# A change to a kernel

A Trainium2 kernel in raw Bass. Each change is traced through the code before it is run; then its result is given, and at the end why.

## The inputs

From the reference program:

~~~python
D_MODEL = 1024
BATCH = 1
SEQ = 256
DEPTH = 2
HGRN_HEADS = 4
HGRN_DIM = 128
HGRN_WIDTH = HGRN_HEADS * HGRN_DIM
RET_HEADS = 4
RET_DIM = 128
RET_WIDTH = RET_HEADS * RET_DIM
SWA_Q_HEADS = 8
SWA_KV_HEADS = 2
SWA_DIM = 64
SWA_Q_WIDTH = SWA_Q_HEADS * SWA_DIM
SWA_KV_WIDTH = SWA_KV_HEADS * SWA_DIM
WINDOW = 128
SWA_BLOCK = 128
N_BRANCHES = 3
CHUNK = 64
ROPE_THETA = 10000.0
N_MEM = 256
X_HEADS = 4
X_DIM = D_MODEL // X_HEADS
PEER_HEADS = 8
PEER_N_KEYS = 128
PEER_N_EXPERTS = PEER_N_KEYS * PEER_N_KEYS
PEER_TOPK = 16
PEER_QDIM = 256
PEER_HALF = PEER_QDIM // 2
PEER_TOK_BLOCK = 128
EPS = 1e-6
NEG_BIG = -1e30
TINY = 1e-30
IN_SIZES = (HGRN_WIDTH,) * 4 + (RET_WIDTH,) * 4 + (SWA_Q_WIDTH, SWA_KV_WIDTH, SWA_KV_WIDTH, N_BRANCHES * D_MODEL)
IN_COLS = int(sum(IN_SIZES))
IN_SPLITS = tuple(int(c) for c in np.cumsum(IN_SIZES)[:-1])
kernel_name = 'hybrid_hgrn2_retnet_swa_peer'
_drawn_inputs = setup_inputs
def setup_inputs(seed: int = 0) -> dict:
    key = jax.random.key(seed)
    ks = jax.random.split(key, 24)
    f32 = jnp.float32
    nrm = lambda k, shape, scale: jax.random.normal(k, shape, f32) * scale
    gain = lambda k, shape: 1.0 + 0.02 * jax.random.normal(k, shape, f32)
    offset = jax.random.randint(ks[2], (BATCH, 1), 0, 4096, dtype=jnp.int32)
    positions = offset + jnp.arange(SEQ, dtype=jnp.int32)[None, :]
    return {
        'x': nrm(ks[0], (BATCH, SEQ, D_MODEL), 1.0),
        'mem': nrm(ks[1], (BATCH, N_MEM, D_MODEL), 1.0),
        'positions': positions,
        'ln_mix': gain(ks[3], (DEPTH, D_MODEL)),
        'w_in': nrm(ks[4], (DEPTH, D_MODEL, IN_COLS), D_MODEL ** -0.5),
        'lb_param': nrm(ks[5], (DEPTH, HGRN_WIDTH), 1.0),
        'hgrn_norm': gain(ks[6], (DEPTH, HGRN_WIDTH)),
        'swa_sinks': nrm(ks[7], (DEPTH, SWA_Q_HEADS), 0.5),
        'w_br_hgrn': nrm(ks[8], (DEPTH, HGRN_WIDTH, D_MODEL), HGRN_WIDTH ** -0.5),
        'w_br_ret': nrm(ks[9], (DEPTH, RET_WIDTH, D_MODEL), RET_WIDTH ** -0.5),
        'w_br_swa': nrm(ks[10], (DEPTH, SWA_Q_WIDTH, D_MODEL), SWA_Q_WIDTH ** -0.5),
        'w_out': nrm(ks[11], (DEPTH, D_MODEL, D_MODEL), D_MODEL ** -0.5),
        'ln_xq': gain(ks[12], (DEPTH, D_MODEL)),
        'ln_xkv': gain(ks[13], (DEPTH, D_MODEL)),
        'w_xq': nrm(ks[14], (DEPTH, D_MODEL, D_MODEL), D_MODEL ** -0.5),
        'w_xk': nrm(ks[15], (DEPTH, D_MODEL, D_MODEL), D_MODEL ** -0.5),
        'w_xv': nrm(ks[16], (DEPTH, D_MODEL, D_MODEL), D_MODEL ** -0.5),
        'w_xo': nrm(ks[17], (DEPTH, D_MODEL, D_MODEL), D_MODEL ** -0.5),
        'ln_ffn': gain(ks[18], (DEPTH, D_MODEL)),
        'peer_wq': nrm(ks[19], (DEPTH, D_MODEL, PEER_HEADS * PEER_QDIM), D_MODEL ** -0.5),
        'peer_keys': nrm(ks[20], (DEPTH, 2, PEER_HEADS, PEER_N_KEYS, PEER_HALF), PEER_HALF ** -0.5),
        'peer_u': nrm(ks[21], (DEPTH, PEER_N_EXPERTS, D_MODEL), D_MODEL ** -0.5),
        'peer_v': nrm(ks[22], (DEPTH, PEER_N_EXPERTS, D_MODEL), PEER_HEADS ** -0.5),
        'ln_final': gain(ks[23], (D_MODEL,)),
    }
def setup_inputs(seed=0):
    import zlib
    import numpy as np
    out = dict(_drawn_inputs(seed))
    spreads = {}
    factors = {'swa_sinks': 4.165, 'ln_xq': 3.651, 'ln_xkv': 3.042, 'ln_final': 2.904}
    for name, (base, spread) in spreads.items():
        noise = np.random.default_rng([zlib.crc32(name.encode()), seed]).standard_normal(out[name].shape)
        drawn = base * np.exp(spread * noise) if base else spread * noise
        out[name] = jnp.asarray(drawn.astype(out[name].dtype))
    for name, factor in factors.items():
        out[name] = (out[name] * factor).astype(out[name].dtype)
    return out
~~~

## The kernel

This version passes the check below. Parts that the changes do not touch are left out, as marked.

~~~python
from contextlib import ExitStack
import numpy as np
import concourse.bass as bass
from concourse import mybir
ALU = mybir.AluOpType
ACT = mybir.ActivationFunctionType
AX = mybir.AxisListType
F32 = mybir.dt.float32
F32R = mybir.dt.float32r
BF16 = mybir.dt.bfloat16
I32 = mybir.dt.int32
U32 = mybir.dt.uint32
P = 128
D = 1024
KC = D // P
T = 256
NT = T // P
# ... lines 18 to 21 left out
HEADS = 4
SWA_DIM = 64
N_MEM = 256
# ... lines 25 to 28 left out
SLOTS = 4
# ... lines 30 to 42 left out
G_RQ, G_RK, G_RV, G_RG, G_SQ, G_SKV, G_HF, G_HQ, G_HI, G_HG = range(10)
G_GATE = 10
G_BR0, G_LATE, G_BR1, G_BR2 = 15, 16, 17, 18
G_BR = (G_BR0, G_BR1, G_BR2)
G_OUT, G_XK, G_XQ, G_XV, G_XO = 19, 21, 23, 25, 27
G_WQ = 29
G_AHEAD = 33
G_MAIN = G_AHEAD + AHEAD // SLOTS
N_MAIN = (NK - AHEAD) // 2
# ... lines 52 to 62 stand in the diff
def lay_constants():
    f = np.float32
    lin = np.arange(64, dtype=f) * (f(1) / f(63))
    lin[-1] = 1
    ret = (10000.0 ** (-lin.astype(np.float64))).astype(f)
# ... lines 68 to 96 left out
def build(nc, a):
    ctx = ExitStack()
    with ctx:
# ... lines 100 to 102 left out
        def sem(name):
            if name not in sems:
                sems[name] = ctx.enter_context(nc.semaphore(name))
            return sems[name]
        x = sb("x", [P, KC, T])
        ring = sb("ring", [P, SLOTS, D])
        w_hi = sb("w_hi", [P, SLOTS, D], F32R)
        w_lo = sb("w_lo", [P, SLOTS, D], F32R)
        h_r = sb("h_r", [P, 2, KC, T], F32R)
        with nc.sbuf_tensor("o_r", [P, 6144], F32R) as o_r:
# ... lines 113 to 115 left out
        ident = sb("ident", [P, P])
# ... lines 117 to 139 left out
        def part(at, *shape, dt=F32, of=arena):
            n = int(np.prod(shape)) // (2 if dt is BF16 else 1)
            v = of[:, at:at + n]
            if of is arena and dt is not F32:
                v = v.bitcast(dt)
            if len(shape) == 1:
                return v
            names = "abcd"[:len(shape)]
            return v.rearrange(f"p ({' '.join(names)}) -> p {' '.join(names)}",
                               **{k: n for k, n in zip(names, shape)})
        rq = part(0, HEADS, T)
        rk = part(1024, HEADS, T)
        rtmp = part(2048, HEADS, T)
        st = part(3072, HEADS, 3 * P)
        rv = part(4608, NT, 512)
        rg = part(5632, HEADS, T)
        rgs = part(6656, HEADS, T)
        hf = part(7680, HEADS, T)
        hq = part(8704, HEADS, T)
# ... lines 159 to 167 stand in the diff
        cosb = part(23552, 2, T)
        sinb = part(24064, 2, T)
        ang = part(2304, T)
        red = part(2816, T)
        posi = part(2816, T, dt=I32)
        rot = part(24576, 2, P)
        rrms = rq
# ... lines 175 to 192 left out
        xv = part(18688, NT, D)
# ... lines 194 to 221 left out
        mn_r = [part(0, KC, N_MEM, of=o_r), part(2048, KC, N_MEM, of=o_r)]
# ... lines 223 to 226 left out
        hr = [h_r[:, 0], h_r[:, 1]]
        gated_r = [part(0, 2, T, of=o_r), part(512, 2, T, of=o_r)]
        bank = ctx.enter_context(nc.psum_tensor("banks", [P, 8, 512], F32))
# ... lines 230 to 245 left out
        def pview(b, banks, pattern, **k):
            return bank[:, b:b + banks, :].rearrange("p b n -> p (b n)").rearrange(pattern, **k)
        def tile_out(n):
            return bank[:, 4 + n % 2, 0:T]
# ... lines 250 to 258 left out
        def bc(ap, axis, n):
            s = list(ap.shape)
            s.insert(axis, n)
            return ap.unsqueeze(axis).to_broadcast(s)
        def loaded(eng, g, s):
            eng.wait_ge(sem(f"slot{s}_loaded"), (g + 1) * 16)
        def used(eng, g, s):
            eng.wait_ge(sem(f"slot{s}_used"), g + 2)
        block = ctx.enter_context(nc.Block())
        @block.sync
        def _(sp):
            sp.dma_start(lbp, a["lb"]).then_inc(sem("lb_loaded"), 16)
            sp.dma_start(smalls[:, :, :], a["small"]).then_inc(sem("small_loaded"), 16)
            def load(g, s):
                sp.dma_start(ring[:, s, :], a["stream"][bass.ds(g * SLOTS + s, 1)].rearrange("a p n -> (a p) n")
                             ).then_inc(sem(f"slot{s}_loaded"), 16)
# ... lines 275 to 278 left out
            for dst, src in ((freq[:, :], a["c_freq"]), (ident[:, :], a["c_ident"]), (iota_f[:, :], a["c_iota"])):
                sp.dma_start(dst, src).then_inc(sem("consts"), 16)
# ... lines 281 to 328 left out
            for n in range(2 * NT):
                sp.wait_ge(sem("final"), n + 1)
                cols = slice(n % 2 * 512, n % 2 * 512 + 512)
                sp.dma_start(a["out"][bass.ds(n // 2, 1), :, cols].rearrange("a p d -> (a p) d"), y_rows[:, n // 2, cols]
                             ).then_inc(sem("stored"), 16)
            sp.wait_ge(sem("stored"), 2 * NT * 16)
# ... lines 335 to 346 left out
        def _(pe):
# ... lines 348 to 350 left out
            pe.sem_inc(sem("spread"), 2)
            for s in range(SLOTS):
                pe.sem_inc(sem(f"slot{s}_used"), 1)
# ... lines 354 to 373 left out
            for l in range(DEPTH):
                def ev(name, n=1, per=1):
                    pe.wait_ge(sem(name), l * per + n)
                def settle():
                    pe.sem_inc(sem("pe_settled"), 1)
                def wait_tile(g, s):
                    pe.wait_ge(sem(f"low{s}"), l * GROUPS + g + 1)
                def bank_free(n):
                    pe.wait_ge(sem("bank_free"), l * TILES + n + 1)
                def all_free(n):
                    pe.wait_ge(sem("bank_free"), l * TILES + n + 2)
                def product3(out, lhs, rhs, first, last):
                    pe.matmul(out, lhs[0], rhs[0], start=first, stop=False)
                    pe.matmul(out, lhs[0], rhs[1], start=False, stop=False)
                    return pe.matmul(out, lhs[1], rhs[0], start=False, stop=last)
                def weights(s, k):
                    return [w[:, s, k * P:(k + 1) * P] for w in (w_hi, w_lo)]
                def feature_tile(g, s, n, src, norm=None, pairs=None, parts=None):
                    wait_tile(g, s)
                    bank_free(n)
                    for k in range(KC):
                        if norm is not None:
                            ev("p_ready", norm * SLOTS + k // 2 + 1, 3 * SLOTS)
                        if parts:
                            ev(parts, k + 1, KC)
                        if pairs and k % 2 == 0:
                            ev(pairs, k // 2 + 1, KC // 2)
                        m = product3(tile_out(s), weights(s, k), [v[:, k, :] for v in src], k == 0, k == KC - 1)
                    m.then_inc(sem(f"slot{s}_used"), 1)
                def wide_tile(g, s, n, src, pairs=None):
                    wait_tile(g, s)
                    bank_free(n)
                    for k in range(KC):
                        if pairs and k % 2 == 0:
                            ev(pairs, k // 2 + 1, KC // 2)
                        hi, lo = weights(s, k)
# ... lines 410 to 428 stand in the diff
                def groups(g0, count, n0, tile, src):
                    settle()
                    with pe.Fori(0, count) as i:
                        group(g0 + i, n0 + i * SLOTS, tile, src)
                settle()
                for t in range(2 * SLOTS):
                    feature_tile(G_RQ + t // SLOTS, t % SLOTS, T_RQ + t, u_r, parts=None if t else "u_ready")
# ... lines 436 to 440 left out
                for n, src in enumerate((rq, rk)):
                    for j in range(2):
                        all_free(T_RQ + (HEADS if n == 0 else HEADS + 2 * j + 2))
                        m = pe.matmul(bank[:, 2 * n + j, :], rot[:, 0, :], src[:, 2 * j:2 * j + 2, :],
                                      start=True, stop=True)
                    m.then_inc(sem("ret_rotated"), 1)
                token_group(G_RV, T_RV, hr)
                group(G_RG, T_RG, feature_tile, hr)
                ev("ret_roped")
                for hd in range(HEADS):
                    pe.matmul(bank[:, hd, 0:2 * P], rk[:, hd, 0:P], rq[:, hd, :], start=True, stop=True)
# ... lines 452 to 461 stand in the diff
                        v = values[:, :, hd * P:(hd + 1) * P]
                        pe.matmul(o[:, 0:P], v[:, 0, :], st[:, hd, 0:P], start=True, stop=True)
                        pe.matmul(o[:, P:T], v[:, 0, :], st[:, hd, P:2 * P], start=True, stop=False)
                        m = pe.matmul(o[:, P:T], v[:, 1, :], st[:, hd, 2 * P:3 * P], start=False, stop=True)
                    return m
                ev("ret_decayed")
                weighted(rv, 6).then_inc(sem("ret_summed"), 1)
                all_free(T_HF)
                for j in range(2):
# ... lines 471 to 476 stand in the diff
                for j in range(2):
                    m = pe.matmul(bank[:, j, :], ones[:, :], rtmp[:, 2 * j:2 * j + 2, :], start=True, stop=True)
                m.then_inc(sem("ret_normsum"), 1)
                group(G_HQ, T_HQ, feature_tile, hr)
                def window_scores(half):
                    p0 = half * SWA_DIM
                    for j in range(4):
                        q = wqk[p0:p0 + SWA_DIM, j, :]
                        k = wqk[p0:p0 + SWA_DIM, 4, :]
# ... lines 486 to 488 left out
                def window_turn(half):
                    ev("win_probs", half + 1, 2)
                    for j in range(4):
                        for n in range(3):
                            m = pe.transpose(bank[:, j, n * P:(n + 1) * P], wp[:, j, n * P:(n + 1) * P], ident[:, :])
                    m.then_inc(sem("win_turned"), 1)
                def window_values(half):
                    ev("win_turned_out", half + 1, 2)
                    p0 = half * SWA_DIM
                    o = pview(6, 2, "p (h t) -> p h t", h=4)
                    for j in range(4):
                        v = wv[:, :, p0:p0 + SWA_DIM]
                        pe.matmul(o[p0:p0 + SWA_DIM, j, 0:P], v[:, 0, :], wpt[:, j, 0:P], start=True, stop=True)
                        pe.matmul(o[p0:p0 + SWA_DIM, j, P:T], v[:, 0, :], wpt[:, j, P:2 * P], start=True, stop=False)
                        m = pe.matmul(o[p0:p0 + SWA_DIM, j, P:T], v[:, 1, :], wpt[:, j, 2 * P:3 * P],
# ... lines 504 to 509 stand in the diff
                if l == 0:
                    rms_sums(square, KC, sem("mem_squared"), 1, bank[:, 6, 0:T]).then_inc(sem("mem_summed"), 1)
                feature_tile(G_HG, 0, T_HG, hr)
                window_turn(0)
                for s in range(1, SLOTS):
                    feature_tile(G_HG, s, T_HG + s, hr)
# ... lines 516 to 519 left out
                group(G_GATE, T_GATE, feature_tile, hr)
                for s in (0, 1):
                    feature_tile(G_GATE + 1, s, T_GATE + 4 + s, hr)
                feature_tile(G_GATE + 1, 2, T_GATE + 6, hr)
                window_turn(1)
                feature_tile(G_GATE + 1, 3, T_GATE + 7, hr)
# ... lines 526 to 547 left out
                def branch_group(b):
                    all_free(T_BR[b])
                    ev("branch_low", (1, 3, 4)[b], 4)
                    for s in range(SLOTS):
# ... lines 552 to 557 left out
                        m.then_inc(sem(f"slot{s}_used"), 1)
# ... lines 559 to 561 left out
                weighted(hi, 6).then_inc(sem("hgrn_summed"), 1)
# ... lines 563 to 573 left out
                for s in range(SLOTS):
                    if s == 2:
                        folded_sum(l * 2)
                    wide_tile(G_XK, s, T_XK + s, wide_r)
                group(G_XK + 1, T_XK + 4, wide_tile, wide_r)
                ev("p_ready", 2 * SLOTS, 3 * SLOTS)
                groups(G_XQ, 2, T_XQ, wide_tile, h_r)
                xs = four.rearrange("p b (c m) -> p (b c) m", c=2)
                for hd in range(XH):
                    all_free(T_XQ + 2 * hd + 2)
                    for t in range(NT):
# ... lines 585 to 588 left out
                token_group(G_XV, T_XV, mn_r)
                ev("x_probs")
                xt = four.rearrange("p b (c t) -> p b c t", c=2)
                for hd in range(XH):
                    for t in range(NT):
                        for c in range(2):
                            m = pe.transpose(xt[:, hd, c, t * P:(t + 1) * P],
                                             xp[:, hd * 2 + t, c * P:(c + 1) * P], ident[:, :])
# ... lines 597 to 603 stand in the diff
                    for c in range(2):
                        m = pe.matmul(xs[:, k, :], xv[:, c, k * P:(k + 1) * P], xpt[:, k // 2, c, :],
                                      start=(c == 0), stop=(c == 1))
                    if k % 2:
                        m.then_inc(sem("x_summed"), 1)
                with pe.Fori(0, 2) as i:
                    for s in range(SLOTS):
                        wide_tile(G_XO + i, s, T_XO + i * SLOTS + s, wide_r, pairs=None if s else "xo_low")
                def key_scores(i, r):
                    pe.wait_ge(sem("bank_free"), l * TILES + T_WQ + (i * 2 + r + 1) * SLOTS + 2)
                    pe.wait_ge(sem("keys_out"), l * 4 + i * 2 + r + 1)
                    for t in range(NT):
                        for k in range(SLOTS):
                            m = pe.matmul(bank[:, 2 * r + t, k * P:(k + 1) * P],
                                          pq[:, r * SLOTS + k, t * P:(t + 1) * P],
                                          keys[:, bass.ds((i * 2 + r) * SLOTS + k, 1), :].rearrange("p a n -> p (a n)"),
# ... lines 620 to 636 left out
                def up(g, s, b, parity):
# ... lines 638 to 641 left out
                    m.then_inc(sem(f"slot{s}_used"), 1)
                def up_wide(g, s, b, parity):
                    wait_tile(g, s)
                    pe.wait_ge(sem("up_free"), l * NK + b + 1)
                    for k in range(KC):
                        hi, lo = weights(s, k)
                        pe.matmul(wide_out(parity), hi, h_r[:, :, k, :], start=(k == 0), stop=False)
                        m = pe.matmul(tile_out(parity), lo, hr[0][:, k, :], start=False, stop=(k == KC - 1))
                    m.then_inc(sem(f"slot{s}_used"), 1)
# ... lines 651 to 690 left out
                def down(g, s, n, parity):
                    wait_tile(g, s)
                    pe.wait_ge(sem("gated"), l * NK + n + 1)
                    for t in range(NT):
# ... lines 695 to 699 left out
                        m.then_inc(sem(f"slot{s}_used") if t else sem("down_half"), 1)
# ... lines 701 to 720 left out
        def _(act):
            def high_part(g, s):
                loaded(act, g, s)
                act.activation(w_hi[:, s, :], ring[:, s, :], ACT.Copy).then_inc(sem(f"high{s}"), 1)
            act.sem_inc(sem("bank_free"), 2)
            act.sem_inc(sem("up_free"), 2)
            act.sem_inc(sem("keys_out"), 2)
            act.sem_inc(sem("keys_read"), 2)
            act.sem_inc(sem("spread_free"), 2)
            for parity in range(2):
                act.sem_inc(sem(f"gates_kept{parity}"), 16)
# ... lines 732 to 737 left out
            def unscaled_high(b, gain):
                for k in (2 * b, 2 * b + 1):
                    act.activation(u_r[0][:, k, :], x[:, k, :], ACT.Copy, scale=gain[:, k:k + 1]).then_inc(sem("u_high"), 1)
# ... lines 741 to 754 left out
            for l in range(DEPTH):
                def ev(name, n=1, per=1):
                    act.wait_ge(sem(name), l * per + n)
                def copied(n):
                    act.wait_ge(sem("bank_free"), l * TILES + n + 2)
                def split_next(g, s):
                    used(act, l * GROUPS + g, s)
                    high_part(l * GROUPS + g + 1, s)
                def parts(src, dst, made, at, per, done):
                    ev(made, at, per)
                    act.activation(dst, src, ACT.Copy).then_inc(sem(done), 1)
                def pair_high(n, b):
                    parts(pair_of(b), hr[0][:, 2 * b:2 * b + 2, :], "p_made", n * SLOTS + b + 1, 3 * SLOTS, "p_high")
                for dst, src in ((posi, a["pos"].partition_broadcast(P).rearrange("p a t -> p (a t)")), (rot, a["c_rot"])):
                    act.dma_start(dst, src).then_inc(sem("rope_tables"), 16)
                split_next(-1, 3)
                take_root(l * 3, 0)
                for t in range(2 * SLOTS):
# ... lines 773 to 775 left out
                    if t == SLOTS:
                        for dst, src in ((decay, a["c_decay"]), (level_mask, a["c_level"]), (window, a["c_window"])):
                            act.dma_start(dst, src).then_inc(sem("tables"), 16)
                        act.dma_start(mem, a["mem"]).then_inc(sem("mem_loaded"), 16)
                def evac(g, s, dst):
                    used(act, l * GROUPS + g, s)
                    act.activation(dst, tile_out(s).rearrange("p (a t) -> p a t", a=dst.shape[1]), ACT.Copy
                                   ).then_inc(sem("bank_free"), 1)
                    high_part(l * GROUPS + g + 1, s)
                def evac_low(g, s, dst):
                    used(act, l * GROUPS + g, s)
                    act.activation(dst, wide_out(s)[:, 1:2, :], ACT.Copy).then_inc(sem("low_out"), 1)
                    high_part(l * GROUPS + g + 1, s)
                def evac_group(g, out, n0=0):
                    for s in range(SLOTS):
                        evac(g, s, out(n0 + s))
                def evac_groups(g0, count, out):
                    with act.Fori(0, count) as i:
                        evac_group(g0 + i, out, i * SLOTS)
                def pass_group(g):
                    for s in range(SLOTS):
# ... lines 797 to 833 stand in the diff
                               scale=1.0 / P).then_inc(sem("ret_rooted"), 1)
                evac_group(G_HQ, by_feature(hq))
                def window_exp(half, heads=range(4)):
                    ev("win_max", half + 1, 2)
                    for j in heads:
                        for t, (c0, c1) in enumerate(((0, P), (P, 3 * P))):
# ... lines 840 to 844 left out
                def window_turned(half):
                    ev("win_turned", half + 1, 2)
                    act.activation(wpt, bank[:, 0:4, 0:3 * P], ACT.Copy).then_inc(sem("win_turned_out"), 1)
                def window_out(half):
                    ev("win_summed", half + 1, 2)
                    p0 = half * SWA_DIM
                    act.activation(branch_r[0][p0:p0 + SWA_DIM, 1, :, :],
                                   pview(6, 2, "p (h t) -> p h t", h=4)[p0:p0 + SWA_DIM], ACT.Copy
                                   ).then_inc(sem("branch_high"), 1)
                if l == 0:
# ... lines 855 to 867 stand in the diff
                                   ).then_inc(sem("hgrn_sig"), 1)
                if l == 0:
                    act.wait_ge(sem("mem_summed"), 1)
                    act.activation(minv[:, :], bank[:, 6, 0:T], ACT.Sqrt, bias=eps[:, :], scale=1.0 / D
                                   ).then_inc(sem("mem_rooted"), 1)
                window_turned(0)
                evac_group(G_HG, by_feature(hg))
# ... lines 875 to 909 left out
                act.activation(hgs, hg, ACT.Sigmoid).then_inc(sem("hgrn_sig"), 1)
# ... lines 911 to 932 left out
                def square_of(k, n):
                    act.wait_ge(sem("bank_free"), l * TILES + n + k + 3)
                    act.activation(square[:, k, :] if k else fold, x[:, k, :], ACT.Square).then_inc(sem("squared"), 1)
                for k in range(KC):
# ... lines 937 to 940 left out
                    square_of(k, T_OUT)
                evac_low(G_XK, 0, by_feature(kT)(0))
                evac_low(G_XK, 1, by_feature(kT)(1))
                take_root(l * 3 + 1)
                evac_low(G_XK, 2, by_feature(kT)(2))
                for b in range(SLOTS):
                    pair_high(1, b)
                    if b == 0:
                        evac_low(G_XK, 3, by_feature(kT)(3))
                    if b == 2:
                        evac_low(G_XK + 1, 0, by_feature(kT)(4))
                act.dma_start(keys, a["keys"][bass.ds(l, 1)].rearrange("a p g n -> (a p) g n")
                              ).then_inc(sem("keys_loaded"), 16)
                for s in range(1, SLOTS):
                    evac_low(G_XK + 1, s, by_feature(kT)(SLOTS + s))
                with act.Fori(0, 2) as i:
                    for s in range(SLOTS):
                        evac_low(G_XQ + i, s, by_feature(xq)(i * SLOTS + s))
                ev("x_max")
# ... lines 960 to 980 stand in the diff
                    for s in range(SLOTS):
                        split_next(G_XO + i, s)
                        k = i * SLOTS + s
                        act.wait_ge(sem("bank_free"), l * TILES + T_XO + k + 3)
                        act.activation(v_r[0][:, k, :], x[:, k, :], ACT.Copy, scale=small[:, gains["ffn"] + k:gains["ffn"] + k + 1]
                                       ).then_inc(sem("v_high"), 1)
                        square_of(k, T_XO)
                take_root(l * 3 + 2)
                for b in range(SLOTS):
                    split_next(G_WQ, b)
                    pair_high(2, b)
                def scores_out(i, r):
                    act.wait_ge(sem("keys_scored"), l * 4 + i * 2 + r + 1)
                    act.wait_ge(sem("keys_read"), l * 4 + i * 2 + r + 1)
                    act.activation(kscore[:, r], bank[:, 2 * r:2 * r + 2, :].rearrange("p t (k n) -> p t k n", k=SLOTS),
                                   ACT.Copy).then_inc(sem("keys_out"), 1)
                for i in range(2):
                    if i:
                        evac(G_WQ + 2, 0, by_feature(pq)(0))
# ... lines 1000 to 1007 left out
                def gelu(g, s, parity, slot):
                    used(act, l * GROUPS + g, s)
                    act.activation(actv[:, slot, :] if isinstance(slot, int) else
                                   actv[:, bass.ds(slot, 1), :].rearrange("p a t -> p (a t)"),
                                   tile_out(parity), ACT.Gelu).then_inc(sem("up_free"), 1)
# ... lines 1013 to 1057 left out
                def up_low(i, r):
                    used(act, l * GROUPS + G_MAIN + i, 2 * r)
                    act.activation(low_half[:, r, :], wide_out(r)[:, 1, :], ACT.Copy).then_inc(sem("up_low"), 1)
                    high_part(l * GROUPS + G_MAIN + i + 1, 2 * r)
                def gelu_whole(n, r):
                    act.wait_ge(sem("up_whole"), l * (NK - AHEAD) + n + 1)
                    act.activation(actv[:, TURN + n, :] if isinstance(n, int) else
                                   actv[:, bass.ds(TURN + n, 1), :].rearrange("p a t -> p (a t)"),
                                   tile_out(r), ACT.Gelu).then_inc(sem("up_free"), 1)
# ... lines 1067 to 1122 left out
        def _(dve):
            chained = [0]
            def link(ins):
                chained[0] += 1
                ins.then_inc(sem("setup_chain"), 1)
                dve.wait_ge(sem("setup_chain"), chained[0])
# ... lines 1129 to 1138 left out
            dve.sem_inc(sem("lb_shifted"), 1)
# ... lines 1140 to 1151 left out
            def low_whole(g, s):
                dve.wait_ge(sem(f"high{s}"), g + 1)
                dve.tensor_tensor(w_lo[:, s, :], ring[:, s, :], w_hi[:, s, :], ALU.subtract).then_inc(sem(f"low{s}"), 1)
# ... lines 1155 to 1165 left out
            def fold_pair(l, b):
# ... lines 1167 to 1170 left out
                dve.tensor_tensor(o, o, square[:, 2 * b:2 * b + 2, :], ALU.add).then_inc(sem("folded"), 1)
# ... lines 1172 to 1179 left out
            for l in range(DEPTH):
                def link(ins):
                    chained[0] += 1
                    ins.then_inc(sem("chain"), 1)
                    dve.wait_ge(sem("chain"), chained[0])
                def ev(name, n=1, per=1):
                    dve.wait_ge(sem(name), l * per + n)
                def settle():
                    dve.sem_inc(sem("settled"), 1)
                def out_of_banks(n):
                    dve.wait_ge(sem("bank_free"), l * TILES + n + 2)
                def low_of(dst, src, hi, high, at, per, done):
                    ev(high, at, per)
                    dve.tensor_tensor(dst, src, hi, ALU.subtract).then_inc(sem(done), 1)
# ... lines 1194 to 1202 left out
                def angle(n, dst, quarter):
# ... lines 1204 to 1210 left out
                    dve.tensor_scalar(dst[:, n, :], red_p, -pi, None, ALU.max).then_inc(sem("angles"), 1)
                    ev("angles", 2 * n + (1 if quarter == 0 else 2), 4)
                def scaled_evac(g, s, dst):
                    used(dve, l * GROUPS + g, s)
                    dve.tensor_tensor(dst, tile_out(s), rinv[:, :], ALU.mult).then_inc(sem("bank_free"), 1)
# ... lines 1216 to 1230 left out
                low_whole(l * GROUPS, 3)
# ... lines 1232 to 1243 left out
                link(dve.tensor_scalar(ang, posf, freq[:, 0:1], None, ALU.mult))
                first_evac(5)
                pair_low(0, 3)
                angle(0, sinb, 0.0)
# ... lines 1248 to 1266 stand in the diff
                out_of_banks(T_SQ)
                ev("tables", 48, 48)
# ... lines 1269 to 1275 stand in the diff
                dve.tensor_tensor(rrms, rrms, rgs, ALU.mult).then_inc(sem("ret_out"), 1)
                low_of(branch_r[1][:, 0, :, :], rrms, branch_r[0][:, 0, :, :], "branch_high", 1, 4, "branch_low")
                mx2 = mx[:, :].rearrange("p (j t) -> p j t", t=2)
                def window_low(half):
                    p0 = half * SWA_DIM
                    low_of(branch_r[1][p0:p0 + SWA_DIM, 1, :, :],
                           pview(6, 2, "p (h t) -> p h t", h=4)[p0:p0 + SWA_DIM],
                           branch_r[0][p0:p0 + SWA_DIM, 1, :, :], "branch_high", 2 + half, 4, "branch_low")
                def window_softmax(half, between=None):
                    ev("win_scored", half + 1, 2)
                    link(dve.scalar_tensor_tensor(wp, bank[:, 0:4, 0:3 * P], SWA_DIM ** -0.5, bc(window, 1, 4),
                                                  ALU.mult, ALU.add))
                    link(dve.tensor_reduce(mx2[:, :, 0], wp[:, :, 0:P], AX.X, ALU.max))
                    link(dve.tensor_reduce(mx2[:, :, 1], wp[:, :, P:3 * P], AX.X, ALU.max))
                    sk = bc(sink[:, half * 4:half * 4 + 4], 2, 2)
                    link(dve.tensor_tensor(mx2, mx2, sk, ALU.max))
                    link(dve.tensor_tensor(esink[:, :].rearrange("p (j t) -> p j t", t=2), sk, mx2, ALU.subtract))
# ... lines 1293 to 1314 left out
                dve.sem_inc(sem("level_ready"), 1)
# ... lines 1316 to 1357 left out
                dve.sem_inc(sem("hgrn_scores"), 1)
# ... lines 1359 to 1361 left out
                def gate_branch(b, tiles=range(SLOTS)):
                    g0 = GATES_OF[b]
                    ev("gates_ready", b + 1, 3)
                    for s in tiles:
# ... lines 1366 to 1369 left out
                        if b == 0:
                            dve.tensor_tensor(o, y, g, ALU.mult).then_inc(sem("bank_free"), 1)
                        else:
                            dve.tensor_tensor(g, y, g, ALU.mult).then_inc(sem("bank_free"), 1)
# ... lines 1374 to 1376 left out
                            dve.tensor_tensor(mixed_end[s], mixed_end[s] if b == 2 else o, g, ALU.add).then_inc(sem("mixed_ready"), 1)
# ... lines 1378 to 1394 left out
                dve.tensor_tensor(hgo, summed, bc(rinv[:, :], 1, HEADS), ALU.mult).then_inc(sem("hgrn_out"), 1)
# ... lines 1396 to 1408 left out
                def add_wide(g, k):
# ... lines 1410 to 1412 left out
                    dve.tensor_tensor(o, o, tile_out(k), ALU.add).then_inc(sem("bank_free"), 1)
# ... lines 1414 to 1421 left out
                def add_low(n, dst):
                    ev("low_out", n + 1, 2 * KC)
                    k = n % KC
                    dve.tensor_tensor(dst[:, k, :], tile_out(k), dst[:, k, :], ALU.add).then_inc(sem("bank_free"), 1)
# ... lines 1426 to 1449 left out
                dve.tensor_tensor(xp, xp, bc(rsum[:, :], 2, N_MEM), ALU.mult).then_inc(sem("x_probs"), 1)
# ... lines 1451 to 1481 left out
                def top16(rows, read=None):
# ... lines 1483 to 1493 left out
                    if read:
                        dve.sem_inc(sem(read), 1)
# ... lines 1496 to 1505 left out
                for t in range(NT):
# ... lines 1507 to 1531 left out
                    for side in range(2):
# ... lines 1533 to 1536 left out
                        if t == NT - 1:
# ... lines 1538 to 1541 left out
                            dve.tensor_tensor(sel[:, side, 2, :].rearrange("p (h k) -> p h k", h=PH), cbest[:, side],
                                              bc(top_p[:, side * PH:(side + 1) * PH], 2, TOPK), ALU.mult).then_inc(sem("selected"), 1)
# ... lines 1544 to 1556 left out
                def spread_out(i, j, parity):
# ... lines 1558 to 1561 left out
                    dve.tensor_tensor(chunk, chunk, table[:, 1], ALU.add).then_inc(sem("spread_free"), 1)
                def low_part(g, s):
                    dve.wait_ge(sem(f"high{s}"), l * GROUPS + g + 1)
# ... lines 1565 to 1567 left out
                for i in range(MIXED):
                    dve.wait_ge(sem("sel_turned_out"), l * NT + i + 1)
# ... lines 1570 to 1601 left out
                def add_up(n, r):
                    dve.wait_ge(sem("up_low"), l * (NK - AHEAD) + n + 1)
                    dve.tensor_tensor(tile_out(r), tile_out(r), low_half[:, r, :], ALU.add).then_inc(sem("up_whole"), 1)
# ... lines 1605 to 1638 left out
                if l + 1 == DEPTH:
                    dve.wait_ge(sem("gfin_loaded"), 16)
                    for t in range(NT):
                        dve.wait_ge(sem("row_rooted"), t + 1)
                        link(dve.reciprocal(mx[:, t:t + 1], mx[:, t:t + 1]))
                        for half in range(2):
                            cols = slice(half * 512, half * 512 + 512)
# ... lines 1646 to 1670 left out
def kernel(x, mem, positions, ln_mix, w_in, lb_param, hgrn_norm, swa_sinks, w_br_hgrn, w_br_ret, w_br_swa, w_out,
           ln_xq, ln_xkv, w_xq, w_xk, w_xv, w_xo, ln_ffn, peer_wq, peer_keys, peer_u, peer_v, ln_final):
    import concourse.bacc as bacc
    from concourse.bass_utils import run_bass_kernel_spmd
    f = np.float32
    def by_chunk(v):
        v = np.asarray(v)
        return np.ascontiguousarray(v.reshape(v.shape[:-1] + (-1, P)).swapaxes(-1, -2))
# ... lines 1679 to 1684 stand in the diff
    for l in range(DEPTH):
        out = stream[l * GROUPS * SLOTS:(l + 1) * GROUPS * SLOTS]
        def put(g, t, s=0):
            out[g * SLOTS + s:g * SLOTS + s + len(t)] = t
        w = np.asarray(w_in[l])
# ... lines 1690 to 1700 stand in the diff
            put(G_BR[b], t)
        keys[l] = np.asarray(peer_keys[l]).transpose(3, 1, 0, 2).reshape(P, 2 * PH, NK)
        u = np.asarray(peer_u[l]).reshape(NK, NK, KC, P).transpose(1, 3, 2, 0).reshape(NK, P, D)
        v = np.asarray(peer_v[l]).reshape(NK, NK, D).transpose(1, 0, 2)
        put(G_AHEAD, np.roll(u[:AHEAD], TURN, axis=0))
        m = out[G_MAIN * SLOTS:G_TAIL * SLOTS].reshape(N_MAIN, SLOTS, P, D)
        m[:, 0::2] = u[AHEAD:].reshape(N_MAIN, 2, P, D)
        m[:, 1::2] = v[:NK - AHEAD].reshape(N_MAIN, 2, P, D)
        put(G_TAIL, v[NK - AHEAD:])
    small = np.concatenate(
        [by_chunk(v) for v in (ln_mix, ln_xq, ln_xkv, ln_ffn, hgrn_norm)]
        + [np.broadcast_to(np.asarray(swa_sinks)[:, None, :], (DEPTH, P, 8))], axis=2)
    arrays = {
        "x": np.ascontiguousarray(np.asarray(x)[0].reshape(T, KC, P).transpose(2, 1, 0)),
        "mem": np.ascontiguousarray(np.asarray(mem)[0].reshape(N_MEM, KC, P).transpose(2, 1, 0)),
        "pos": np.asarray(positions),
# ... lines 1717 to 1732 left out
~~~

## The check

Each version is built for the chip and then run in the instruction-level simulator with its race detector on. The run must end, and the outputs must be finite and agree with the reference within bounds. A version can fail by a data race, a semaphore race, a deadlock, NaN or inf, wrong values, a read of memory that it has not written, or a refusal by the build. The simulator fills memory that was never written with NaN and refuses most reads of bytes that still belong to an earlier tile. The race detector takes semaphore waits and drains, with what follows from them, as order. Queue order serves between TensorE's matmuls and transposes, except in the row-tile case below; on another engine it does not order a compute instruction's write after an earlier compute instruction's read, whatever the distance. It also counts as data races, when nothing orders them, two engines on one PSUM bank and 32-partition quadrant, reads included; two matmuls from different row tiles of one tiling mode into one bank and quadrant; and two Pool instructions in which different Q7 cores both read or both write the same 16 partitions, the cores being counted from each operand's start partition. A wait on an engine's compute instruction covers its earlier compute instructions. Most reads of SBUF or PSUM bytes last written under another tensor's name are refused, padding included.

## Change 1, to the kernel above

~~~diff
--- before.py
+++ after.py
@@ -52,11 +52,11 @@
 G_TAIL = G_MAIN + N_MAIN
 N_TAIL = AHEAD // SLOTS
 GROUPS = G_TAIL + N_TAIL
-T_RQ, T_RV, T_RG, T_SQ, T_SKV, T_HF, T_HQ, T_HI, T_HG, T_GATE = 0, 8, 12, 16, 20, 24, 28, 32, 36, 40
-T_LATE = 64
-T_BR = (60, 68, 72)
-T_OUT, T_XK, T_XQ, T_XV, T_XO, T_WQ, TILES = 76, 84, 92, 100, 108, 116, 132
-P_RV, P_SV, P_HI, P_XV, PAIRS = 0, 2, 3, 5, 9
+T_RQ, T_RV, T_RG, T_SQ, T_SKV, T_HF, T_HQ, T_HI, T_HG, T_GATE = 0, 8, 10, 14, 18, 20, 24, 28, 30, 34
+T_LATE = 58
+T_BR = (54, 62, 66)
+T_OUT, T_XK, T_XQ, T_XV, T_XO, T_WQ, TILES = 70, 78, 86, 94, 98, 106, 122
+P_RV, P_HI, P_XV, PAIRS = 0, 1, 2, 4
 SQUARES = KC + KC + KC // 2
 GATES_OF = (0, KC, 2 * KC)
 LEVELS = (0, 1, 2, 4, 8, 16, 32, 64, 128)
@@ -159,9 +159,9 @@
         hi = part(9728, NT, 512)
         hg = part(10752, HEADS, T)
         wqk = part(11776, 5, T)
-        wtmp = part(13056, 5, T)
         wv = part(14336, NT, P)
         gates = part(14592, 24, T)
+        sv_cols = part(20480, T)
         decay = part(20736, HEADS, 3 * P)
         level_mask = part(22272, 7, P, dt=I32)
         window = part(23168, 3 * P)
@@ -410,19 +410,20 @@
                         pe.matmul(wide_out(s), hi, src[:, :, k, :], start=(k == 0), stop=False)
                         m = pe.matmul(tile_out(s), lo, src[:, 0, k, :], start=False, stop=(k == KC - 1))
                     m.then_inc(sem(f"slot{s}_used"), 1)
-                def token_pair(g, s, n, src):
-                    wait_tile(g, s)
-                    wait_tile(g, s + 1)
-                    for t in range(NT):
-                        bank_free(n + t)
-                        for k in range(KC):
-                            m = product3(tile_out(t).rearrange("p (a n) -> p a n", a=2),
-                                         [v[:, k, t * P:(t + 1) * P] for v in src],
-                                         [w[:, s:s + 2, k * P:(k + 1) * P] for w in (w_hi, w_lo)], k == 0, k == KC - 1)
-                        m.then_inc(sem("token_half") if t == 0 else sem(f"slot{s}_used"), 1)
                 def token_group(g, n, src):
-                    for s in (0, 2):
-                        token_pair(g, s, n + s, src)
+                    for s in range(SLOTS):
+                        wait_tile(g, s)
+                        for t in range(NT):
+                            if s == 0:
+                                bank_free(n + t)
+                            for c in range(2):
+                                k = 2 * s + c
+                                m = product3(bank[:, 4 + t, :], [v[:, k, t * P:(t + 1) * P] for v in src],
+                                             [w[:, s, c * 512:(c + 1) * 512] for w in (w_hi, w_lo)], k == 0, k == KC - 1)
+                            if t:
+                                m.then_inc(sem(f"slot{s}_used"), 1)
+                            elif s == SLOTS - 1:
+                                m.then_inc(sem("token_half"), 1)
                 def group(g, n, tile, src):
                     for s in range(SLOTS):
                         tile(g, s, n + s, src)
@@ -452,10 +453,11 @@
                     m = pe.matmul(bank[:, hd, 2 * P:3 * P], rk[:, hd, P:T], rq[:, hd, P:T], start=True, stop=True)
                 m.then_inc(sem("ret_scored"), 1)
                 group(G_SQ, T_SQ, feature_tile, hr)
-                token_pair(G_SKV, 0, T_SKV, hr)
-                feature_tile(G_SKV, 2, T_SKV + 2, hr)
-                wait_tile(G_SKV, 3)
-                pe.sem_inc(sem("slot3_used"), 1)
+                for s in range(2):
+                    feature_tile(G_SKV, s, T_SKV + s, hr)
+                for s in range(2, SLOTS):
+                    wait_tile(G_SKV, s)
+                    pe.sem_inc(sem(f"slot{s}_used"), 1)
                 def weighted(values, out0):
                     for hd in range(HEADS):
                         o = pview(out0, 2, "p (h t) -> p h t", h=HEADS)[:, hd, :]
@@ -471,6 +473,9 @@
                     pe.matmul(bank[:, j, :], rot[:, 1, :], wqk[:, 2 * j:2 * j + 2, :], start=True, stop=True)
                 pe.matmul(bank[:, 2, 0:T], rot[:, 1, :], wqk[:, 4, :], start=True, stop=True
                           ).then_inc(sem("win_rotated"), 1)
+                for t in range(NT):
+                    m = pe.transpose(bank[:, 3, t * P:(t + 1) * P], sv_cols[:, t * P:(t + 1) * P], ident[:, :])
+                m.then_inc(sem("sv_turned"), 1)
                 group(G_HF, T_HF, feature_tile, hr)
                 ev("win_roped")
                 ev("ret_squared")
@@ -504,6 +509,7 @@
                                       start=False, stop=True)
                     m.then_inc(sem("win_summed"), 1)
                 ev("ret_rooted")
+                ev("sv_out")
                 window_scores(0)
                 token_group(G_HI, T_HI, hr)
                 ev("ret_out")
@@ -597,7 +603,7 @@
                     m.then_inc(sem("x_turned"), 1)
                 token_group(G_XV + 1, T_XV + SLOTS, mn_r)
                 for k in range(KC):
-                    if k in (0, 6):
+                    if k in (0, 4):
                         all_free(T_XO - 2 if k == 0 else T_XO)
                     if k % 2 == 0:
                         ev("x_turned_out", k // 2 + 1, XH)
@@ -797,37 +803,39 @@
                         split_next(g, s)
                 def by_feature(dst):
                     return lambda n: dst[:, bass.ds(n, 1), :]
-                def evac_pair(g, s, pair, dst, cols=2 * P):
-                    ev("token_half", pair + 1, PAIRS)
-                    act.activation(dst(0), tile_out(0)[:, 0:cols], ACT.Copy).then_inc(sem("bank_free"), 1)
-                    used(act, l * GROUPS + g, s)
-                    act.activation(dst(1), tile_out(1)[:, 0:cols], ACT.Copy).then_inc(sem("bank_free"), 1)
-                    act.sem_inc(sem(f"slot{s + 1}_used"), 1)
-                    high_part(l * GROUPS + g + 1, s)
-                    high_part(l * GROUPS + g + 1, s + 1)
-                def evac_tokens(g, pair, dst, n0=0):
-                    for s in (0, 2):
-                        evac_pair(g, s, pair + s // 2,
-                                  lambda t: dst[:, t, bass.ds((n0 + s) * P, 2 * P)])
-                def rv_out(s):
-                    evac_pair(G_RV, s, P_RV + s // 2, lambda t: rv[:, t, s * P:(s + 2) * P])
-                rv_out(0)
+                def token_half(t, g, n, dst):
+                    if t == 0:
+                        ev("token_half", n + 1, PAIRS)
+                    else:
+                        used(act, l * GROUPS + g, SLOTS - 1)
+                    act.activation(dst(t), bank[:, 4 + t, :], ACT.Copy).then_inc(sem("bank_free"), 1)
+                    if t:
+                        high_part(l * GROUPS + g + 1, SLOTS - 1)
+                def token_halves(g, n, dst):
+                    for t in range(NT):
+                        token_half(t, g, n, dst)
+                ev("angles", 2, 4)
+                act.activation(sinb[:, 0, :], sinb[:, 0, :], ACT.Sin).then_inc(sem("trig"), 1)
+                act.activation(cosb[:, 0, :], cosb[:, 0, :], ACT.Sin).then_inc(sem("trig"), 1)
+                for s in range(SLOTS - 1):
+                    split_next(G_RV, s)
+                token_halves(G_RV, P_RV, lambda t: rv[:, t, :])
+                evac_group(G_RG, by_feature(rg))
                 ev("angles", 4, 4)
-                act.activation(sinb, sinb, ACT.Sin).then_inc(sem("trig"), 1)
-                act.activation(cosb, cosb, ACT.Sin).then_inc(sem("trig"), 1)
-                rv_out(2)
-                evac_group(G_RG, by_feature(rg))
+                act.activation(sinb[:, 1, :], sinb[:, 1, :], ACT.Sin).then_inc(sem("trig"), 1)
+                act.activation(cosb[:, 1, :], cosb[:, 1, :], ACT.Sin).then_inc(sem("trig"), 1)
                 copied(T_SQ)
                 act.activation(rgs, rg, ACT.Sigmoid).then_inc(sem("ret_sig"), 1)
                 evac_group(G_SQ, by_feature(wqk))
-                evac_pair(G_SKV, 0, P_SV, lambda t: wv[:, t, :], P)
-                evac(G_SKV, 2, wqk[:, 4:5, :])
+                evac(G_SKV, 0, sv_cols.rearrange("p (a t) -> p a t", a=1))
+                evac(G_SKV, 1, wqk[:, 4:5, :])
+                split_next(G_SKV, 2)
                 split_next(G_SKV, 3)
-                copied(T_SKV + 3)
-                act.sem_inc(sem("bank_free"), 1)
                 ev("ret_summed")
                 ro = pview(6, 2, "p (h t) -> p h t", h=HEADS)
                 act.activation(rtmp, ro, ACT.Square).then_inc(sem("ret_squared"), 1)
+                ev("sv_turned")
+                act.activation(wv, bank[:, 3, 0:2 * P].rearrange("p (t n) -> p t n", t=NT), ACT.Copy).then_inc(sem("sv_out"), 1)
                 evac_group(G_HF, by_feature(hf))
                 ev("ret_normsum")
                 act.activation(rrms, pview(0, 2, "p (h t) -> p h t", h=HEADS), ACT.Sqrt, bias=eps[:, :],
@@ -855,13 +863,14 @@
                     act.wait_ge(sem("mem_loaded"), 16)
                     act.activation(square, mem, ACT.Square).then_inc(sem("mem_squared"), 1)
                 parts(rrms, branch_r[0][:, 0, :, :], "ret_out", 1, 1, "branch_high")
-                def hi_out(s):
-                    evac_pair(G_HI, s, P_HI + s // 2, lambda t: hi[:, t, s * P:(s + 2) * P])
                 def gate_out(q):
                     evac(G_GATE + q // SLOTS, q % SLOTS, gates[:, q:q + 1, :])
-                hi_out(0)
+                split_next(G_HI, 0)
                 window_exp(0)
-                hi_out(2)
+                split_next(G_HI, 1)
+                token_half(0, G_HI, P_HI, lambda t: hi[:, t, :])
+                split_next(G_HI, 2)
+                token_half(1, G_HI, P_HI, lambda t: hi[:, t, :])
                 copied(T_HI)
                 for n, (dst, src, scale) in enumerate(((cum, hf, 1.0), (kin, hf, -1.0), (qin, hq, 1.0))):
                     act.activation(dst, src.rearrange("p h t -> p (h t)"), ACT.Sigmoid, scale=scale
@@ -960,21 +969,19 @@
                 xs = four.rearrange("p b (c m) -> p (b c) m", c=2)
                 for c in range(8):
                     if c == 4:
-                        ev("token_half", P_XV + 1, PAIRS)
-                        act.activation(xv[:, 0, 0:2 * P], tile_out(0), ACT.Copy).then_inc(sem("bank_free"), 1)
+                        split_next(G_XV, 0)
                     act.activation(xp[:, c, :], xs[:, c, :], ACT.Exp, bias=negm[:, c:c + 1],
                                    scale=(2 * P) ** -0.5, accum_out=rsum[:, c:c + 1]).then_inc(sem("x_exp"), 1)
-                used(act, l * GROUPS + G_XV, 0)
-                act.activation(xv[:, 1, 0:2 * P], tile_out(1), ACT.Copy).then_inc(sem("bank_free"), 1)
-                act.sem_inc(sem("slot1_used"), 1)
-                for s in (0, 1):
-                    high_part(l * GROUPS + G_XV + 1, s)
-                evac_pair(G_XV, 2, P_XV + 1, lambda t: xv[:, t, 2 * P:4 * P])
+                split_next(G_XV, 1)
+                split_next(G_XV, 2)
+                token_halves(G_XV, P_XV, lambda t: xv[:, t, 0:512])
                 for hd in range(XH):
                     ev("x_turned", hd + 1, XH)
                     act.activation(xpt[:, hd], bank[:, hd, :].rearrange("p (c t) -> p c t", c=2), ACT.Copy
                                    ).then_inc(sem("x_turned_out"), 1)
-                evac_tokens(G_XV + 1, P_XV + 2, xv, SLOTS)
+                for s in range(SLOTS - 1):
+                    split_next(G_XV + 1, s)
+                token_halves(G_XV + 1, P_XV + 1, lambda t: xv[:, t, 512:1024])
                 for b in range(4):
                     parts(xs[:, 2 * b:2 * b + 2, :], xo_r[0][:, 2 * b:2 * b + 2, :], "x_summed", b + 1, 4, "xo_high")
                 for i in range(2):
@@ -1248,19 +1255,19 @@
                 first_evac(6)
                 first_evac(7)
                 angle(0, cosb, 0.25)
+                def rope(dst, rotated, n, tiles):
+                    link(dve.tensor_tensor(rotated, rotated, bc(sinb[:, n, :], 1, tiles), ALU.mult))
+                    link(dve.tensor_tensor(dst, dst, bc(cosb[:, n, :], 1, tiles), ALU.mult))
+                    return dve.tensor_tensor(dst, dst, rotated, ALU.add)
+                out_of_banks(T_RV)
+                ev("trig", 2, 4)
+                ev("ret_rotated", 1, 2)
+                link(rope(rq, pview(0, 2, "p (h t) -> p h t", h=HEADS), 0, HEADS))
+                ev("ret_rotated", 2, 2)
+                rope(rk, pview(2, 2, "p (h t) -> p h t", h=HEADS), 0, HEADS).then_inc(sem("ret_roped"), 1)
                 link(dve.tensor_scalar(ang, posf, freq[:, 1:2], None, ALU.mult))
                 angle(1, sinb, 0.0)
                 angle(1, cosb, 0.25)
-                def rope(dst, rotated, tmp, n, tiles):
-                    link(dve.tensor_tensor(tmp, rotated, bc(sinb[:, n, :], 1, tiles), ALU.mult))
-                    link(dve.tensor_tensor(dst, dst, bc(cosb[:, n, :], 1, tiles), ALU.mult))
-                    return dve.tensor_tensor(dst, dst, tmp, ALU.add)
-                out_of_banks(T_RV)
-                ev("trig", 2, 2)
-                ev("ret_rotated", 1, 2)
-                link(rope(rq, pview(0, 2, "p (h t) -> p h t", h=HEADS), rtmp, 0, HEADS))
-                ev("ret_rotated", 2, 2)
-                rope(rk, pview(2, 2, "p (h t) -> p h t", h=HEADS), rtmp, 0, HEADS).then_inc(sem("ret_roped"), 1)
                 ev("ret_sig")
                 link(dve.tensor_tensor(rgs, rgs, rg, ALU.mult))
                 ev("ret_scored")
@@ -1269,7 +1276,8 @@
                 dve.tensor_tensor(st, bank[:, 0:4, 0:3 * P], decay, ALU.mult).then_inc(sem("ret_decayed"), 1)
                 out_of_banks(T_HF)
                 ev("win_rotated")
-                rope(wqk, pview(0, 3, "p (h t) -> p h t", h=6)[:, 0:5, :], wtmp, 1, 5).then_inc(sem("win_roped"), 1)
+                ev("trig", 4, 4)
+                rope(wqk, pview(0, 3, "p (h t) -> p h t", h=6)[:, 0:5, :], 1, 5).then_inc(sem("win_roped"), 1)
                 ev("ret_rooted")
                 link(dve.reciprocal(rrms, rrms))
                 link(dve.tensor_tensor(rrms, rrms, pview(6, 2, "p (h t) -> p h t", h=HEADS), ALU.mult))
@@ -1679,6 +1687,8 @@
     def tiles(w):
         rows, cols = w.shape
         return w.reshape(rows // P, P, cols // P, P).transpose(2, 1, 0, 3).reshape(cols // P, P, -1)
+    def token_tiles(w):
+        return w.reshape(SLOTS, 2, P, -1, 512).transpose(3, 0, 2, 1, 4).reshape(-1, P, D)
     stream = np.empty((DEPTH * GROUPS * SLOTS, P, D), f)
     keys = np.empty((DEPTH, P, 2 * PH, NK), f)
     pair = np.concatenate([np.r_[j * SWA_DIM:(j + 1) * SWA_DIM, (j + 4) * SWA_DIM:(j + 5) * SWA_DIM] for j in range(4)])
@@ -1690,11 +1700,13 @@
         hq, hf, hi, hg, rq, rk, rv, rg, sq, sk, sv, gl = np.split(w, np.cumsum([512] * 9 + [P, P]), axis=1)
         gl = np.roll(gl, -D, axis=1)
         late = (GATES_OF[2] + SLOTS) * P
-        for g, part in ((G_RQ, rq), (G_RK, rk), (G_RV, rv), (G_RG, rg), (G_SQ, sq[:, pair]), (G_HF, hf), (G_HQ, hq),
-                        (G_HI, hi), (G_HG, hg), (G_GATE, gl[:, :late]), (G_LATE, gl[:, late:]), (G_XK, w_xk[l]), (G_XV, w_xv[l]), (G_OUT, w_out[l]),
+        for g, part in ((G_RQ, rq), (G_RK, rk), (G_RG, rg), (G_SQ, sq[:, pair]), (G_HF, hf), (G_HQ, hq),
+                        (G_HG, hg), (G_GATE, gl[:, :late]), (G_LATE, gl[:, late:]), (G_XK, w_xk[l]), (G_OUT, w_out[l]),
                         (G_XQ, w_xq[l]), (G_XO, w_xo[l]), (G_WQ, peer_wq[l])):
             put(g, tiles(np.asarray(part)))
-        for s, part in enumerate((sv, sv, sk, sk)):
+        for g, part in ((G_RV, rv), (G_HI, hi), (G_XV, w_xv[l])):
+            put(g, token_tiles(np.asarray(part)))
+        for s, part in enumerate((sv, sk, sk, sk)):
             put(G_SKV, tiles(part), s)
         for b, part in enumerate((w_br_ret[l], np.asarray(w_br_swa[l])[pair], w_br_hgrn[l])):
             t = tiles(np.asarray(part)).reshape(4, 2, P, 512).transpose(0, 2, 1, 3).reshape(4, P, D)
~~~

### Trace

**Step 1. The hunks.**
1. `T_*`: a token group counts 2 tiles, SKV counts 2, and `TILES` is 122. `P_*`: `PAIRS` is 4.
2. `wtmp` goes; `sv_cols` is arena 20480..20735.
3. `token_pair` goes; `token_group` accumulates over four slots into banks 4 and 5, 512 columns each.
4. SKV: two feature tiles, then two slots only released.
5. PE transposes `sv_cols` into bank 3, with `sv_turned`.
6. PE waits `sv_out` before `window_scores(0)`.
7. x values: `all_free` at k 0 and 4.
8. ACT: `token_half`, `token_halves`, `trig` in four parts, SKV evacuations, and `wv` from bank 3.
9. ACT: the HI evacuation is interleaved with `window_exp(0)`.
10. ACT: XV evacuation through `token_halves`.
11. DVE: `rope` works in place in PSUM, and `angle(1, ...)` comes after the ret ropes.
12. The window rope waits `trig` 4.
13. Host: `token_tiles`, and SKV packed sv, sk, sk, sk.

**Step 2. Tile constants.** RQ and RK take 0..7, RV 8..9, RG 10..13, SQ 14..17, SKV 18..19, HF 20..23, HQ 24..27, HI 28..29, HG 30..33, and gates 34..53. BR0 is 54..57, late 58..61, BR1 62..65, BR2 66..69, OUT 70..77, XK 78..85, XQ 86..93, XV 94..97, XO 98..105, WQ 106..121. The total of 122 agrees if each of the two XV groups counts 2, at 94 and 96.

**Step 3. Does the new accumulation hold?** For s=0, c=0 the index k is 0, so `start` is set once in bank 4 and once in bank 5. For s=3, c=1, k is 7 and stops. The two groups sit in different banks, so neither `first_mm` clears the other's bits; the Trainium skill's PSUM page gives the zero region as one bank by the written quadrants. The output is 512 fp32, one bank exactly. The weight slice `c * 512` matches `token_tiles`, whose row is (c, 512) for row block 2s+c. The values are right.

**Step 4. Bank waits for RV.** `bank_free` starts at 2. `bank_free(8)` asks for 9, that is 7 evacuations, so tile 6 (bank 4) is out. `bank_free(9)` asks for 10, so tile 7 is out. RG tile 10 asks for 11, nine evacuations, and the ninth is rv t=0. This closes for RV. HI at 28 has the same form and follows four HQ tiles.

**Step 5. Slot counters.** Each s gives one `slot{s}_used` at t=1, and ACT waits `used` once per slot: `split_next` for 0..2 and `token_half(1)` for 3. In SKV, can `pe.sem_inc(sem("slot2_used"))` overtake the SQ matmul's increment? `wait_tile(G_SKV, 2)` needs `low2`, which follows ACT's high part, which waited for that SQ increment. Ordered.

**Step 6. In-place rope.** `tensor_tensor(rotated, rotated, bc(sinb...))` has one PSUM input and fp32 PSUM output on DVE, which is legal. The last add takes `dst` from SBUF and `rotated` from PSUM, again one PSUM input. The rq rope touches banks 0 and 1 while PE may write 2 and 3, which are other banks. PE's next write to 0..3 is behind `ev("ret_roped")`. The window rope touches banks 0..2 while PE and ACT use bank 3. No collision there.

**Step 7. Trig split.** `angles` 2 precedes the first two Sin calls and `angles` 4 the second two. DVE waits `trig` 2 before the ret ropes and 4 before the window rope. Could ACT hang on `angles` 4? DVE needs only `ret_rotated` 2, which PE gives before RV. It proceeds. `ang` and `red` lie inside `rtmp`; ACT's Square into `rtmp` is behind `ret_summed`, hence behind `ret_decayed`, later than `angle(1)` on DVE. The placement of `posf` is left out.

**Step 8. sv path.** ACT writes `sv_cols` as evacuation 18; `all_free(T_HF)` asks for 22, that is 20 evacuations, before the transposes. Bank 3 was last read by DVE's `st` product, and PE passed `ret_decayed`. ACT waits `sv_turned`, writes `wv`, and PE waits `sv_out` before scores overwrite bank 3. `sv_cols` shares bytes with gates tile 23 and the end of `xv`; ACT writes gates 23 only after `sv_turned`. Closed.

**Step 9. XV, first group.** `token_group(G_XV, T_XV, mn_r)` uses n=94. For layer 0, 94 evacuations of tiles 0..93 bring `bank_free` to 96. The waits are 95 and 96; both are met. ACT's `token_halves(G_XV, P_XV, ...)` adds two, giving 98. `token_half` counts P_RV 0, P_HI 1, XV 2, then 3; those agree with `PAIRS` 4.

**Step 10. XV, second group.** The line stands unchanged as context: `token_group(G_XV + 1, T_XV + SLOTS, mn_r)`. Now n = 94 + 4 = 98, where step 2 needs 96. At s=0, t=0, `bank_free(98)` waits for 0 + 98 + 1 = 99. The semaphore holds 98. Under the old numbering the first group counted four evacuations, so n = 104 was right: wait 105, with 106 reached.

**Step 11. Can anything else supply the 99th?** ACT next serves `x_turned` (increments `x_turned_out`), then `split_next(G_XV + 1, 0)`, which waits for slot 0 to be used by the blocked PE group. The third and fourth XV evacuations need `token_half` 4, also from that group. XO additions need `x_summed` and XO matmuls, later on PE. The removed `act.sem_inc(sem("bank_free"), 1)` belonged to SKV, and the new count of 20 before HF already excludes it. DVE's `x_probs` increments no bank counter. The cross-check is `all_free(T_XO - 2)`: it asks for 98, the count after the first XV group, and stands after this call. Nothing raises the value to 99.

**Step 12. Remaining places.** The k in (0, 4) waits ask for 98 and 100, consistent with XV at 94..97, but PE never reaches them. The host packing of RV, HI and XV matches step 3.

**Step 13. Weighing.** The stale offset `T_XV + SLOTS` is met in layer 0 on every schedule: PE waits for 99 with 98 available, and ACT waits for PE. No earlier race appears in the printed lines. The forecast is a hang at the second XV token group.

Verdict before the run: it deadlocks (chance of passing: 3 in 100).

### Result

The version deadlocked.

~~~text
DeadlockException: Deadlock detected!
simulate(): machine quiescent with 48 timeline(s) still parked — deadlock:
  core 0 I-12559: parked on SemWait { wait: SyncWait { sync_type: semaphore, id: 129, ant_name: Some("slot0_used"), wait_mode: sem_ge_imm, wait_value: Some(28), wait_reg: None }, receive_overhead_ns: 4 }
  core 0 I-15387: parked on SemWait { wait: SyncWait { sync_type: semaphore, id: 227, ant_name: Some("xo_high"), wait_mode: sem_ge_imm, wait_value: Some(1), wait_reg: None }, receive_overhead_ns: 7 }
  core 0 I-19582: parked on SemWait { wait: SyncWait { sync_type: semaphore, id: 111, ant_name: Some("low0"), wait_mode: sem_ge_reg, wait_value: None, wait_reg: Some("SP_SP___fori_65_i_snap_68") }, receive_overhead_ns: 0 }
  core 0 I-3420: parked on SemWait { wait: SyncWait { sync_type: semaphore, id: 134, ant_name: Some("bank_free"), wait_mode: sem_ge_imm, wait_value: Some(99), wait_reg: None }, receive_overhead_ns: 29 }
[cut]
~~~

## Trying a fix

Steps 10 and 11 already found this fault: the message's `bank_free` wait of 99 is PE's at tile 98, where 98 is reached. Its `slot0_used` wait of 28 fits ACT's `split_next(G_XV + 1, 0)`. A repair has to start the second group at tile 96. The list is cut.

~~~diff
--- before.py
+++ after.py
@@ -602,5 +602,5 @@
                                              xp[:, hd * 2 + t, c * P:(c + 1) * P], ident[:, :])
                     m.then_inc(sem("x_turned"), 1)
-                token_group(G_XV + 1, T_XV + SLOTS, mn_r)
+                token_group(G_XV + 1, T_XV + NT, mn_r)
                 for k in range(KC):
                     if k in (0, 4):
~~~

With `T_XV + NT` the second group waits for 97 and 98, and the first group's two evacuations give 98. Banks 4 and 5 are then out, and the fourth `token_half` follows ACT's third wait through `bank_free`. The later waits for 98 and 100 match. The patch adds no count. The remaining risk is a fault hidden behind the hang: a left-out tile offset, or reuse of the `sv_cols` bytes in layer 1. A pass is the likelier outcome. Chance of passing: 85 in 100.

The patched version passed the check.

The run confirms that tile 96 frees the second group and that no further fault shows in the simulator; the patched version was not run on a chip. The patch cures the fault: the waits of 97 and 98 still cover the copies out of banks 4 and 5. It gives up no overlap and no part of the change. The printed lines show no other place to mend. The doubt about a left-out tile offset was a guess.

## Why change 1 failed

The deciding rule is the code's own semaphore arithmetic: a wait for at least a count is met only if enough increments can happen before it without the waiter. Before the change the group evacuated four tiles, so the offset `SLOTS` was also the tile count. Now that count is `NT`.

On a chip the same unsatisfiable wait would hang; the Trainium skill's page on debugging hangs lists such waits as a cause (not run).

The trace in hindsight. The forecast was right. Step 10 decided it, and step 11 closed the cycle.

Step 7: "DVE needs only `ret_rotated` 2" is false. DVE also waits `trig` 2 and, through `out_of_banks(T_RV)`, `bank_free` 10; ACT gives `trig` 2 before its `angles` 4 wait, and `bank_free` 10 stands for the eight RQ and RK tiles, which PE's `all_free` also awaits before the last `ret_rotated`, so the closure stands.

Step 8: "evacuation 18" is tile 18, the 19th evacuation.

Step 11: "The third and fourth XV evacuations need `token_half` 4" is loose for the fourth, whose own wait is `used` on slot 3 and which only follows the third in ACT's order; both signals come from the blocked group.

Step 7 left the place of `posf` open, an unprinted line. The pass of the patched version settles it for the simulator.

To carry over. When a change alters how many tiles a group counts, recompute each call's tile offset, unchanged context lines included, and compare the awaited value with the evacuations that can happen before it.
